# A change to a kernel

A Trainium2 kernel in raw Bass. Each change is traced through the code before it is run; then its result is given, and at the end why.

## The inputs

From the reference program:

~~~python
D_MODEL = 2048
BATCH = 1
SEQ = 512
DEPTH = 1
D_HEAD = 64
N_ATTN_HEADS = D_MODEL // 256
D_VALUE = 2 * D_HEAD
ATTN_WIDTH = N_ATTN_HEADS * D_VALUE
CONV_WIDTH = D_MODEL // 2
CONV_SIZE = 3
Q_BLOCK = 128
ROPE_THETA = 10000.0
NORM_EPS = 1e-5
DEEPNORM_ALPHA = (2.0 * DEPTH) ** 0.25
DEEPNORM_BETA = (8.0 * DEPTH) ** -0.25
SEG_WIDTHS = (ATTN_WIDTH, ATTN_WIDTH, ATTN_WIDTH, ATTN_WIDTH,
              CONV_WIDTH, CONV_WIDTH, CONV_WIDTH, CONV_WIDTH,
              D_MODEL, D_MODEL)
IN_WIDTH = sum(SEG_WIDTHS)
SEG_SPLITS = tuple(int(v) for v in np.cumsum(SEG_WIDTHS)[:-1])
kernel_name = "hybrid_diffattn_shortconv_gated_deepnorm"
_drawn_inputs = setup_inputs
def setup_inputs(seed: int = 0) -> dict:
    key = jax.random.key(seed)
    ks = jax.random.split(key, 20)
    f32 = jnp.float32
    L, D = DEPTH, D_MODEL
    nrm = lambda k, shape: jax.random.normal(k, shape, f32)
    x = nrm(ks[0], (BATCH, SEQ, D))
    c = nrm(ks[1], (BATCH, D))
    positions = jnp.broadcast_to(jnp.arange(SEQ, dtype=jnp.int32), (BATCH, SEQ))
    w_mod = nrm(ks[2], (L, D, 3 * D)) * (0.2 * D ** -0.5)
    b_mod = nrm(ks[3], (L, 3 * D)) * 0.02
    col_scale = jnp.concatenate([
        jnp.full((w,), DEEPNORM_BETA if i in (2, 6) else 1.0, f32)
        for i, w in enumerate(SEG_WIDTHS)])
    w_in = nrm(ks[4], (L, D, IN_WIDTH)) * (D ** -0.5) * col_scale
    lq1 = nrm(ks[5], (L, D_HEAD)) * 0.1
    lk1 = nrm(ks[6], (L, D_HEAD)) * 0.1
    lq2 = nrm(ks[7], (L, D_HEAD)) * 0.1
    lk2 = nrm(ks[8], (L, D_HEAD)) * 0.1
    subln_gain = 1.0 + 0.02 * nrm(ks[9], (L, D_VALUE))
    conv_w = nrm(ks[10], (L, CONV_SIZE, CONV_WIDTH)) * (CONV_SIZE ** -0.5)
    w_proj_a = nrm(ks[11], (L, ATTN_WIDTH, D)) * (DEEPNORM_BETA * ATTN_WIDTH ** -0.5)
    w_proj_b = nrm(ks[12], (L, CONV_WIDTH, D)) * (DEEPNORM_BETA * CONV_WIDTH ** -0.5)
    w_out = nrm(ks[13], (L, D, D)) * (DEEPNORM_BETA * D ** -0.5)
    ln_gain = 1.0 + 0.02 * nrm(ks[14], (L, D))
    ln_bias = 0.02 * nrm(ks[15], (L, D))
    return {"x": x, "c": c, "positions": positions, "w_mod": w_mod, "b_mod": b_mod,
            "w_in": w_in, "lambda_q1": lq1, "lambda_k1": lk1, "lambda_q2": lq2,
            "lambda_k2": lk2, "subln_gain": subln_gain, "conv_w": conv_w,
            "w_proj_a": w_proj_a, "w_proj_b": w_proj_b, "w_out": w_out,
            "ln_gain": ln_gain, "ln_bias": ln_bias}
def setup_inputs(seed=0):
    import zlib
    import numpy as np
    out = dict(_drawn_inputs(seed))
    spreads = {}
    factors = {'b_mod': 8.0,
     'lambda_q1': 200.0,
     'lambda_k1': 8.0,
     'lambda_q2': 8.0,
     'lambda_k2': 8.0,
     'subln_gain': 111.29,
     'conv_w': 4.026,
     'w_proj_a': 3.367,
     'w_proj_b': 4.109,
     'ln_gain': 21.425,
     'ln_bias': 21.331}
    for name, (base, spread) in spreads.items():
        noise = np.random.default_rng([zlib.crc32(name.encode()), seed]).standard_normal(out[name].shape)
        drawn = base * np.exp(spread * noise) if base else spread * noise
        out[name] = __import__('jax').numpy.asarray(drawn.astype(out[name].dtype))
    for name, factor in factors.items():
        out[name] = (out[name] * factor).astype(out[name].dtype)
    return out
~~~

## The kernel

This version passes the check below. Parts that the changes do not touch are left out, as marked.

~~~python
from contextlib import ExitStack
import numpy as np
import concourse.bass as bass
from concourse import mybir
F32 = mybir.dt.float32
F32R = mybir.dt.float32r
I32 = mybir.dt.int32
ALU = mybir.AluOpType
ACT = mybir.ActivationFunctionType
AX = mybir.AxisListType
P = 128
D = 2048
T = 512
KT = D // P
HEADS = 8
DH = 64
SEG = 1024
NT = T // P
COLS = 512
GATE_A, GATE_B = 8 * SEG, 8 * SEG + D
# ... lines 21 to 24 left out
RAW_START = 4
BASE = 1
GROUPS = 4
MOD_UNITS = 8
MOD_SLOTS = 4
MOD_STEPS = 4
LEAD = 3
SLOTS = 4
HC_HALVES, HC_BLOCKS = 16, 2
# ... lines 34 to 42 stand in the diff
PROB_AT = {3: 0, 2: 512, 0: 896, 1: 1024}
PACKED = 1280
C_IDENT, C_MASK, C_MEAN, C_FREQ, C_SIGN, C_ONE, C_WIDTH = 0, 128, 256, 384, 385, 386, 387
def constants():
# ... lines 47 to 56 left out
def decoder_block(nc, x, xT, cT, positions, w_mod, b_mod, b_cols, w_in, lams, gain, conv_w, w_tail,
                  ln_gain, ln_bias, consts, out):
    ctx = ExitStack()
    with ctx:
        def sb(name, shape, dt=F32, scope=None):
            return (scope or ctx).enter_context(nc.sbuf_tensor(name, shape, dt))
        def sem(name):
            return ctx.enter_context(nc.semaphore(name))
        raw = sb("raw", [P, 2, 4, COLS])
        w_hi = sb("w_hi", [P, SLOTS, 2, COLS], F32R)
        w_lo = sb("w_lo", [P, SLOTS, 2, COLS], F32R)
        act_hi = sb("act_hi", [P, KT, T], F32R)
        act_lo = sb("act_lo", [P, KT, T], F32R)
# ... lines 70 to 72 left out
        sin = sb("sin", [P, T])
        c_col = sb("c_col", [P, KT])
        b_col = sb("b_col", [P, 2 * KT])
        conv_col = sb("conv_col", [P, HEADS * 3])
# ... lines 77 to 83 stand in the diff
        row_max = sb("row_max", [P, 4])
        neg_max = sb("neg_max", [P, 8])
        row_sum = sb("row_sum", [P, 8])
        stats = sb("stats", [P, NT, D // COLS, 6])
        mean_var = sb("mean_var", [P, NT, 2])
        rstd = sb("rstd", [P, NT])
        def stage(name_shapes):
            scope = ExitStack()
            made = [sb(n, s, d, scope) for n, s, d in name_shapes]
            scope.close()
# ... lines 94 to 99 stand in the diff
            place.close()
        ln_g, ln_b = stage([("ln_g", [P, D], F32), ("ln_b", [P, D], F32)])
# ... lines 102 to 116 stand in the diff
                               ("y_lo", [P, HEADS, T], F32R)])
        res, x_tok = stage([("res", [P, NT, D], F32), ("x_tok", [P, NT, D], F32)])
        acc = ctx.enter_context(nc.psum_tensor("acc", [P, 4, COLS], F32))
        sc = ctx.enter_context(nc.psum_tensor("sc", [P, 3, 512], F32))
        misc = ctx.enter_context(nc.psum_tensor("misc", [P, 512], F32))
        ident = cst[:, C_IDENT:C_IDENT + P]
        mask = cst[:, C_MASK:C_MASK + P]
# ... lines 124 to 129 stand in the diff
        mod_landed = [sem(f"mod_landed{s}") for s in range(4)]
        mod_step = sem("mod_step")
        sum_clear = sem("sum_clear")
        mod_reduced = sem("mod_reduced")
# ... lines 134 to 138 left out
        u_lo_ready = sem("u_lo_ready")
        raw_landed = [sem("raw_landed0"), sem("raw_landed1")]
        hi_ready = sem("hi_ready")
        lo_ready = sem("lo_ready")
        half_done = sem("half_done")
        bank_full = [sem(f"bank_full{n}") for n in range(3)]
        bank_drained = [sem(f"bank_drained{n}") for n in range(4)]
# ... lines 146 to 153 left out
        scores_done = sem("scores_done")
# ... lines 155 to 158 left out
        pt_ready = sem("pt_ready")
        o_done = sem("o_done")
        o_drained = sem("o_drained")
        mean_done = sem("mean_done")
        rms_ready = sem("rms_ready")
        ya_done = sem("ya_done")
        yb_done = sem("yb_done")
# ... lines 166 to 168 left out
        h_split = sem("h_split")
        late_in = sem("late_in")
        step = sem("step")
        var_ready = sem("var_ready")
# ... lines 173 to 179 stand in the diff
            for g in range(GROUPS):
                if g >= 2:
                    pool.wait_ge(mod_reduced, g - 1)
                pool.memset(mod_sum[:, g % 2], 0.0).then_inc(sum_clear, 1)
            pool.wait_ge(u_lo_ready, KT)
            with pool.Fori(0, HEADS) as i:
                for m in range(4):
                    pool.wait_ge(gate_free, i * 4 + (m + 1))
                    pool.dma_start(gate_in[:, :],
                                   w_mod[bass.ds(i * (2 * P) + (m // 2) * P, P),
                                         2 * D + (m % 2) * (D // 2):2 * D + (m % 2 + 1) * (D // 2)]
# ... lines 191 to 197 stand in the diff
            sp.dma_start(b_col[:, :], b_cols).then_inc(small_in, 16)
# ... lines 199 to 204 stand in the diff
            def conv_unit(s, col, raw_slot):
                rows = w_in[s * 4 * P:(s + 1) * 4 * P, 4 * SEG:8 * SEG]
                quarter(rows, col, raw_slot)
            def quarter(rows, col, raw_slot):
                view = rows.rearrange("(k p) (g c) -> p k g c", p=P, g=4)
                for k in range(4):
                    sp.dma_start(raw[:, raw_slot, k, :].rearrange("p (g c) -> p g c", g=4),
                                 view[:, k, :, bass.ds(col, P)]).then_inc(raw_landed[raw_slot], 16)
            for g in range(GROUPS):
                for n in range(MOD_UNITS):
                    unit = g * MOD_UNITS + n
                    if unit >= MOD_SLOTS:
                        sp.wait_ge(mod_step, (unit + 1) * MOD_STEPS)
                    for part, first_col in enumerate((D, 0)):
                        cols = slice(first_col + g * COLS, first_col + (g + 1) * COLS)
                        rows = w_mod[n * 2 * P:(n + 1) * 2 * P, cols]
                        sp.dma_start(w_mod_in[:, unit % MOD_SLOTS, part],
                                     rows.rearrange("(k p) c -> p k c", p=P)
                                     ).then_inc(mod_landed[unit % MOD_SLOTS], 16)
                    if n == 3:
# ... lines 225 to 260 stand in the diff
                sp.dma_start(out[t * P:(t + 1) * P, cols], res[:, t, cols]).then_inc(stored, 16)
            sp.wait_ge(stored, 16 * 2 * NT)
        @block.scalar
# ... lines 264 to 307 stand in the diff
                    act.wait_ge(yb_done, i + BASE)
                    act.wait_ge(ya_done, i + BASE)
                    copy(plain[:, :], acc[:, n, :]).then_inc(bank_drained[n], 1)
# ... lines 311 to 326 stand in the diff
                    act.wait_ge(o_done, i + BASE)
                    copy(v_tok[:, :], misc[:, :]).then_inc(v_ready, 1)
                if s in (2, 4):
# ... lines 330 to 333 left out
                    for t in (3, 2, 0, 1):
                        b, c0 = SCORE_AT[t]
                        w = (t + 1) * P
                        e = act.activation(prob[:, PROB_AT[t]:PROB_AT[t] + w], sc[:, b, c0:c0 + w],
                                           ACT.Exp, bias=neg_max[:, 4 * m + t:4 * m + t + 1],
                                           scale=DH ** -0.5,
                                           accum_out=row_sum[:, 4 * m + t:4 * m + t + 1])
                    e.then_inc(exp_done, 1)
                if s == 6:
                    act.wait_ge(p_turned, i + 1 + BASE)
                    act.wait_ge(o_done, i + BASE)
                    copy(prob_t[:, 0:512], sc[:, 0, :])
                    copy(prob_t[:, 512:1024], sc[:, 1, :])
                    copy(prob_t[:, 1024:1280], sc[:, 2, 0:256]).then_inc(pt_ready, 1)
                if s == 7:
                    act.wait_ge(o_done, i + 1 + BASE)
                    act.wait_ge(ya_done, i + BASE)
                    copy(o_f[:, :], misc[:, :])
                    act.activation(o_sq[:, :], misc[:, :], ACT.Square).then_inc(o_drained, 1)
                    act.wait_ge(bank_full[0], i * 2 + 2)
                    act.wait_ge(yb_done, i + BASE)
# ... lines 355 to 378 stand in the diff
                        for n in range(4):
                            if n < 3:
                                act.wait_ge(bank_full[n], i * 2 + (A_BLOCK0 + 1))
# ... lines 382 to 389 stand in the diff
                    if s == 7:
                        act.wait_ge(y_split, 2 * HEADS)
                        for n in range(4):
                            act.wait_ge(h_ready, i * 4 + BASE)
                            if n < 3:
                                act.wait_ge(bank_full[n], i * 2 + (B_BLOCK0 + 1))
                            else:
                                act.wait_ge(half_done, i * MERGE_HALVES + (B0 + 8 + BASE))
                            act.activation(sig_b[:, n, :], acc[:, n, :], ACT.Sigmoid
                                           ).then_inc(bank_drained[n], 1)
                    if last and s > 7:
                        act.wait_ge(half_done, O0 - 4 + BASE)
                        for k in range(3 * (s - 8), 3 * (s - 8) + 3):
                            copy(act_hi[:, k, :], h[:, k, :]).then_inc(h_hi_ready, 1)
# ... lines 404 to 424 left out
        def _(dve):
            count = [0, 0]
            def own(ins):
                ins.then_inc(step, 1)
                count[1] += 1
            def settle(i=0, per=0):
                dve.wait_ge(step, i * per + (count[0] + count[1]))
            def close(per, times=1):
                assert per == count[1], (per, count)
                count[0] += per * times
# ... lines 435 to 442 stand in the diff
            dve.sem_inc(lo_ready, RAW_START)
# ... lines 444 to 450 stand in the diff
                for a in range(2):
                    for part in range(2):
                        e = MOD_STEPS * unit + 2 * a + part
# ... lines 454 to 456 left out
                        else:
                            dve.wait_ge(sum_clear, g + 1)
                        dve.scalar_tensor_tensor(dst, w_mod_in[:, unit % MOD_SLOTS, part, a, :],
# ... lines 460 to 465 stand in the diff
                dve.scalar_tensor_tensor(mod[:, KT + 4 * g:KT + 4 * g + 4], misc[:, 8 * g:8 * g + 4], 1.0,
                                         b_col[:, KT + 4 * g:KT + 4 * g + 4], ALU.add, ALU.add
                                         ).then_inc(mod_ready, 1)
            def u_lo(g):
                for k in range(4 * g, 4 * g + 4):
                    dve.wait_ge(u_ready, k + 1)
                    dve.tensor_tensor(act_lo[:, k, :], x_in[:, k, :], act_hi[:, k, :].bitcast(F32),
                                      ALU.subtract).then_inc(u_lo_ready, 1)
            for g in range(GROUPS):
                for n in range(MOD_UNITS):
# ... lines 476 to 489 stand in the diff
            own(dve.tensor_reduce(lam_dot[:, 0:1], lam_in[:, 0, :], AX.X, ALU.add))
            dve.tensor_reduce(lam_dot[:, 1:2], lam_in[:, 2, :], AX.X, ALU.add).then_inc(lam_sem, 1)
            ang, turns = gate[:, 0:T], gate[:, T:2 * T]
# ... lines 493 to 498 left out
            for table, shift in ((cos, 0.25), (sin, 0.0)):
# ... lines 500 to 505 left out
                for part in two_pi[1:]:
                    own(dve.scalar_tensor_tensor(table[:, :], turns, -part, table[:, :], ALU.mult, ALU.add))
                    settle()
                own(dve.tensor_scalar(table[:, :], table[:, :], shift * 2 * np.pi, 3.1415925, ALU.add, ALU.min))
# ... lines 510 to 516 stand in the diff
            own(dve.tensor_tensor(neg_lam[:, :], neg_lam[:, :], lam_exp[:, 0:1], ALU.subtract))
            own(dve.tensor_scalar(gain_col[:, :], gain_col[:, :], 1.0 - LAMBDA_INIT, None, ALU.mult))
            dve.wait_ge(sin_done, 2)
            own(dve.tensor_scalar(sin[:, :], sin[:, :], cst[:, C_SIGN:C_SIGN + 1], None, ALU.mult))
            dve.wait_ge(u_lo_ready, KT)
            own(dve.memset(prod[:, 0:2], 0.0))
# ... lines 523 to 529 stand in the diff
                    own(dve.tensor_tensor(turned[:, :], turned[:, :], sin[:, :], ALU.mult))
                    settle_hc()
                    dve.tensor_tensor(dst[:, :], plain[:, :], turned[:, :], ALU.add).then_inc(qk_ready, 1)
                dve.wait_ge(bank_drained[3], i * 2 + 1 + BASE)
# ... lines 534 to 538 left out
            def attend_and_convolve(i, s, settle_hc, base):
                if s % 2 == 1:
# ... lines 541 to 544 left out
                    dve.scalar_tensor_tensor(dst, gate_in[:, :], c_col[:, bass.ds(i * 2 + m // 2, 1)],
                                             dst, ALU.mult, ALU.add).then_inc(gate_free, 1)
                if s in (2, 4):
                    m = (s - 2) // 2
                    dve.wait_ge(scores_done, i * 2 + (m + 1 + BASE))
                    for t in range(NT):
                        b, c0 = SCORE_AT[t]
                        edge = sc[:, b, c0 + t * P:c0 + (t + 1) * P]
                        ins = dve.tensor_tensor(edge, edge, mask, ALU.min)
                    own(ins)
                    settle_hc()
                    for t in range(NT):
                        b, c0 = SCORE_AT[t]
# ... lines 558 to 580 left out
                if s == 7:
# ... lines 582 to 611 left out
                    dve.tensor_tensor(ya[:, bass.ds(i, 1), :].rearrange("p a t -> p (a t)"),
                                      o_f[:, :], z_a[:, :], ALU.mult).then_inc(ya_done, 1)
# ... lines 614 to 621 left out
                rotate(i + 1, lambda: settle(i, HC_STEPS))
            close(HC_STEPS, HEADS - 1)
            for s in range(8):
# ... lines 625 to 658 stand in the diff
                dve.tensor_tensor(act_lo[:, k, :], h[:, k, :], act_hi[:, k, :].bitcast(F32), ALU.subtract
                                  ).then_inc(h_split, 1)
            def merge_b(i, last=False):
                for s in range(MERGE_HALVES):
# ... lines 663 to 666 left out
                for n in range(4):
                    if n < 3:
                        dve.wait_ge(bank_full[n], i * 2 + (B_BLOCK0 + 2))
                    else:
                        dve.wait_ge(half_done, i * MERGE_HALVES + (B0 + MERGE_HALVES + BASE))
                    dve.wait_ge(bank_drained[n], i * 2 + (B_BLOCK0 + 1 + BASE))
                    dve.tensor_tensor(sig_b[:, n, :], acc[:, n, :], sig_b[:, n, :], ALU.mult
                                      ).then_inc(bank_drained[n], 1)
# ... lines 675 to 711 left out
            for t in range(NT):
# ... lines 713 to 715 left out
                for n in range(2):
                    cols = slice(n * (D // 2), (n + 1) * (D // 2))
# ... lines 718 to 723 left out
                for n in range(2):
                    cols = slice(n * (D // 2), (n + 1) * (D // 2))
                    dve.scalar_tensor_tensor(res[:, t, cols], res[:, t, cols], rstd[:, t:t + 1],
                                             ln_b[:, cols], ALU.mult, ALU.add).then_inc(y_ready, 1)
        @block.tensor
        def _(pe):
            def three(dst, a_hi, a_lo, b_hi, b_lo, first, last):
                pe.matmul(dst, a_hi, b_hi, start=first, stop=False)
                pe.matmul(dst, a_hi, b_lo, start=False, stop=False)
# ... lines 733 to 739 stand in the diff
                    for kk in range(2):
                        k = 2 * at + kk
                        cols = slice(n * P, (n + 1) * P)
                        ends = at == 0 and kk == 0, at == n_halves - 1 and kk == 1
                        if tokens:
                            ins = three(acc[:, n, :], m_hi[:, k, cols], m_lo[:, k, cols],
                                        w_hi[:, slot, kk, :], w_lo[:, slot, kk, :], *ends)
                        else:
                            ins = three(acc[:, n, :], w_hi[:, slot, kk, cols], w_lo[:, slot, kk, cols],
                                        m_hi[:, k, :], m_lo[:, k, :], *ends)
                    if n == 3:
# ... lines 751 to 756 stand in the diff
            for g in range(GROUPS):
                pe.wait_ge(mod_step, (g + 1) * MOD_UNITS * MOD_STEPS + MOD_SLOTS * MOD_STEPS)
                for part in range(2):
                    for n in range(4):
                        at = 8 * g + 4 * part + n
# ... lines 762 to 770 stand in the diff
                    pe.wait_ge(o_drained, i + BASE)
                    for t in range(NT):
                        ins = pe.transpose(misc[:, t * P:(t + 1) * P], v_f[:, t * P:(t + 1) * P], ident)
                    ins.then_inc(v_turned, 1)
                    pe.wait_ge(pt_ready, i + BASE)
                    pe.wait_ge(rms_ready, i + BASE)
# ... lines 777 to 779 left out
                if s in (1, 3):
                    m = (s - 1) // 2
                    rows = slice(m * DH, (m + 1) * DH)
                    for t in range(NT):
                        b, c0 = SCORE_AT[t]
                        ins = pe.matmul(sc[:, b, c0:c0 + (t + 1) * P], q_f[rows, t * P:(t + 1) * P],
                                        k_f[rows, 0:(t + 1) * P], start=True, stop=True)
                    ins.then_inc(scores_done, 1)
                if s == 5:
                    pe.wait_ge(p_ready, i + 1 + BASE)
                    for j in range(NT):
                        b, c0 = SCORE_AT[3 - j]
                        for t in range(j, NT):
                            ins = pe.transpose(sc[:, b, c0 + (t - j) * P:c0 + (t - j + 1) * P],
                                               prob0[:, PROB_AT[t] + j * P:PROB_AT[t] + (j + 1) * P], ident)
                    ins.then_inc(p_turned, 1)
                if s == 6:
                    pe.wait_ge(v_ready, i + 1)
                    pe.wait_ge(pt_ready, i + 1 + BASE)
                    for j in range(NT):
                        a = PROB_AT[3 - j]
                        ins = pe.matmul(misc[:, j * P:T], v_tok[:, j * P:(j + 1) * P],
                                        prob_t[:, a:a + T - j * P], start=(j == 0), stop=(j == NT - 1))
                    ins.then_inc(o_done, 1)
                if s == 7:
                    pe.wait_ge(o_drained, i + 1 + BASE)
                    pe.matmul(sc[:, 2, :], mean_mat, o_sq[:, :], start=True, stop=True
                              ).then_inc(mean_done, 1)
            with pe.Fori(0, HEADS - 1) as i:
                for s in range(8):
                    half(HEAD0, i, HC_HALVES, s, 1, 2, s, 8, act_hi, act_lo)
                    attend(i, s)
                for s in range(8):
                    half(HEAD0, i, HC_HALVES, s + 8, 2, 2, s, 8, act_hi, act_lo)
# ... lines 814 to 827 stand in the diff
                        dst = misc[:, :] if n == 3 else sc[:, n, :]
                        ins = pe.matmul(dst, mean_mat, gate[:, n * 512:(n + 1) * 512], start=True, stop=True)
                    ins.then_inc(gate_reduced, 1)
# ... lines 831 to 837 left out
            for t in range(NT):
                for s in range(SLOTS, OUT_HALVES):
                    pe.wait_ge(lo_ready, O0 + last * OUT_HALVES + s + 1 + RAW_START)
                    for kk in range(2):
# ... lines 842 to 848 stand in the diff
                else:
                    ins.then_inc(half_done, SLOTS)
def kernel(x, c, positions, w_mod, b_mod, w_in, lambda_q1, lambda_k1, lambda_q2, lambda_k2,
# ... lines 852 to 873 left out
    ins, sent = {}, {}
# ... lines 875 to 877 left out
        ins[name] = nc.dram_tensor(f"in_{name}", v.shape, mybir.dt.from_np(v.dtype), kind="ExternalInput").ap()
# ... lines 879 to 882 left out
~~~

## The check

Each version is built for the chip and then run in the instruction-level simulator with its race detector on. The run must end, and the outputs must be finite and agree with the reference within bounds. A version can fail by a data race, a semaphore race, a deadlock, NaN or inf, wrong values, a read of memory that it has not written, or a refusal by the build. The simulator fills memory that was never written with NaN and refuses most reads of bytes that still belong to an earlier tile.

## Change 1, to the kernel above

~~~diff
--- before.py
+++ after.py
@@ -34,9 +34,13 @@
 MERGE_HALVES, MERGE_BLOCKS = 12, 2
 OUT_HALVES, OUT_BLOCKS = 8, 1
 MERGES = D // COLS
-HEAD0 = HC_HALVES // 2
-A0, A_BLOCK0 = HEADS * HC_HALVES, HEADS * HC_BLOCKS
-B0, B_BLOCK0 = A0 + MERGES * MERGE_HALVES, A_BLOCK0 + MERGES * MERGE_BLOCKS
+G_HALVES = 4
+HEAD0 = GROUPS * G_HALVES + 2
+G_TILES = 3
+A0, A_BLOCK0 = HEAD0 + HEADS * HC_HALVES - HC_HALVES // 2, HEADS * HC_BLOCKS
+A_END0 = A0 + (MERGES - 1) * MERGE_HALVES
+A_END_BLOCK = A_BLOCK0 + (MERGES - 1) * MERGE_BLOCKS
+B0, B_BLOCK0 = A_END0 + 4, A_END_BLOCK + 1
 O0, O_BLOCK0 = B0 + MERGES * MERGE_HALVES, B_BLOCK0 + MERGES * MERGE_BLOCKS
 HALVES = O0 + (D // COLS) * OUT_HALVES
 SCORE_AT = {3: (0, 0), 2: (1, 0), 0: (1, 384), 1: (2, 0)}
@@ -77,7 +81,6 @@
         gain_col = sb("gain_col", [P, 1])
         eps_col = sb("eps_col", [P, 1])
         mod = sb("mod", [P, 2 * KT])
-        lam_in = sb("lam_in", [P, 4, DH])
         lam_dot = sb("lam_dot", [P, 2])
         lam_exp = sb("lam_exp", [P, 2])
         neg_lam = sb("neg_lam", [P, 1])
@@ -94,6 +97,7 @@
             return made
         with ExitStack() as place:
             mod_sum = sb("mod_sum", [P, 2, 2, COLS], F32, place)
+            lam_in = sb("lam_in", [P, 4, DH], F32, place)
             place.close()
         with ExitStack() as place:
             sig_b = sb("sig_b", [P, 4, T], F32, place)
@@ -102,15 +106,16 @@
         yb = sb("yb", [P, HEADS, T])
         x_in, w_mod_in = stage([("x_in", [P, KT, T], F32),
                                 ("w_mod_in", [P, MOD_SLOTS, 2, 2, COLS], F32)])
-        (ya, gate_in, q_raw, q_rot, k_raw, k_rot, q_f, k_f, v_f, v_tok, z_a, e_a, prob0, prob1,
+        (sig_a, ya, gate_in, q_raw, q_rot, k_raw, k_rot, v_f, v_tok, z_a, e_a, prob0, prob1,
          prob_t, o_f, prod, mix) = stage([
-            ("ya", [P, HEADS, T], F32), ("gate_in", [P, D // 2], F32),
+            ("sig_a", [P, 4, T], F32), ("ya", [P, HEADS, T], F32), ("gate_in", [P, D // 2], F32),
             ("q_raw", [P, T], F32), ("q_rot", [P, T], F32), ("k_raw", [P, T], F32),
-            ("k_rot", [P, T], F32), ("q_f", [P, T], F32), ("k_f", [P, T], F32),
+            ("k_rot", [P, T], F32),
             ("v_f", [P, T], F32), ("v_tok", [P, T], F32), ("z_a", [P, T], F32),
             ("e_a", [P, T], F32), ("prob0", [P, PACKED], F32), ("prob1", [P, PACKED], F32),
             ("prob_t", [P, PACKED], F32), ("o_f", [P, T], F32), ("prod", [P, T + 2], F32),
             ("mix", [P, T], F32)])
+        q_f, k_f = prob_t[:, 0:T], prob_t[:, T:2 * T]
         cb_f, cc_f = prob1[:, 0:T], prob1[:, T:2 * T]
         z_b, e_b, o_sq, rms = q_raw, q_rot, k_raw, k_rot
         h, y_hi, y_lo = stage([("h", [P, KT, T], F32), ("y_hi", [P, HEADS, T], F32R),
@@ -124,6 +129,7 @@
         mean_mat = cst[:, C_MEAN:C_MEAN + P]
         one_col = cst[:, C_ONE:C_ONE + 1]
         small_in = sem("small_in")
+        c_in = sem("c_in")
         x_landed = sem("x_landed")
         bias_in = sem("bias_in")
         sums_clear = sem("sums_clear")
@@ -173,7 +179,7 @@
         std_ready = sem("std_ready")
         y_ready = sem("y_ready")
         stored = sem("stored")
-        SMALL = 7
+        SMALL = 6
         block = ctx.enter_context(nc.Block())
         @block.gpsimd
         def _(pool):
@@ -191,7 +197,7 @@
                                    ).then_inc(gate_landed, 16)
         @block.sync
         def _(sp):
-            sp.dma_start(c_col[:, :], cT).then_inc(small_in, 16)
+            sp.dma_start(c_col[:, :], cT).then_inc(c_in, 16)
             sp.dma_start(cst[:, :], consts).then_inc(small_in, 16)
             sp.dma_start(sin[:, :].bitcast(I32), positions.broadcast_to([P, T])).then_inc(small_in, 16)
             sp.dma_start(conv_col[:, :], conv_w).then_inc(small_in, 16)
@@ -199,6 +205,8 @@
             sp.dma_start(gain_col[:, :], gain).then_inc(small_in, 16)
             sp.dma_start(lam_in[:, :, :].rearrange("p a d -> p (a d)"),
                          lams.broadcast_to([P, 4 * DH])).then_inc(small_in, 16)
+            def wait_raw(i, per, u):
+                sp.wait_ge(lo_ready, i * (2 * per) + (2 * (u - 1) + RAW_START))
             def head_unit(s, col, raw_slot):
                 rows = w_in[s * 4 * P:(s + 1) * 4 * P, 0:4 * SEG]
                 quarter(rows, col, raw_slot)
@@ -225,36 +233,51 @@
                         sp.dma_start(x_in[:, 4 * g:4 * g + 4, :],
                                      xT[g * 4 * P:(g + 1) * 4 * P, :].rearrange("(k p) t -> p k t", p=P)
                                      ).then_inc(x_landed, 16)
-                    if n == 5:
-                        if g >= 2:
-                            sp.wait_ge(lo_ready, 2 * (g - 1) + RAW_START)
-                        head_unit(g, 0, g % 2)
-            def wait_raw(i, per, u):
-                sp.wait_ge(lo_ready, i * (2 * per) + (2 * (u - 1) + RAW_START))
+                    if n == 6:
+                        if g >= 1:
+                            wait_raw(0, 0, 2 * g)
+                        head_unit(g, 0, 0)
+                    if n == 7:
+                        if g >= 1:
+                            wait_raw(0, 0, 2 * g + 1)
+                        rows = w_in[g * 4 * P:(g + 1) * 4 * P, GATE_A:GATE_A + G_TILES * P]
+                        sp.dma_start(raw[:, 1, :, 0:G_TILES * P], rows.rearrange("(k p) c -> p k c", p=P)
+                                     ).then_inc(raw_landed[1], 64)
+            wait_raw(0, 0, 2 * GROUPS)
+            sp.dma_start(raw[:, 0, :, :].rearrange("p a (b c) -> p (a b) c", c=P),
+                         w_in[:, GATE_A + G_TILES * P:GATE_A + (G_TILES + 1) * P].rearrange(
+                             "(k p) c -> p k c", p=P)).then_inc(raw_landed[0], 64)
             with sp.Fori(0, HEADS - 1) as i:
                 for s in range(8):
-                    wait_raw(i, 8, 4 + s)
+                    unit = HEAD0 // 2 + s
+                    wait_raw(i, 8, unit)
                     if s < 4:
-                        conv_unit(s, i * P, s % 2)
+                        conv_unit(s, i * P, unit % 2)
                     else:
-                        head_unit(s - 4, i * P + P, s % 2)
+                        head_unit(s - 4, i * P + P, unit % 2)
             for s in range(4):
-                wait_raw(HEADS - 1, 8, 4 + s)
-                conv_unit(s, (HEADS - 1) * P, s % 2)
-            for first, gate_col, proj in ((A0 // 2, GATE_A, 4), (B0 // 2, GATE_B, 6)):
-                with sp.Fori(0, MERGES) as i:
-                    for s in range(6):
-                        w, r, c0 = (w_in, s, gate_col) if s < 4 else (w_tail, proj + s - 4, 0)
-                        rows = w[r * 4 * P:(r + 1) * 4 * P, bass.ds(i * COLS + c0, COLS)]
-                        wait_raw(i, 6, first + s)
-                        sp.dma_start(raw[:, s % 2], rows.rearrange("(k p) c -> p k c", p=P)
-                                     ).then_inc(raw_landed[s % 2], 64)
+                unit = HEAD0 // 2 + s
+                wait_raw(HEADS - 1, 8, unit)
+                conv_unit(s, (HEADS - 1) * P, unit % 2)
+            def plain_unit(w, r, col, i, per, unit):
+                wait_raw(i, per, unit)
+                sp.dma_start(raw[:, unit % 2], w[r * 4 * P:(r + 1) * 4 * P, bass.ds(col, COLS)].rearrange(
+                    "(k p) c -> p k c", p=P)).then_inc(raw_landed[unit % 2], 64)
+            with sp.Fori(0, MERGES - 1) as i:
+                for s in range(4):
+                    plain_unit(w_in, s, i * COLS + (GATE_A + COLS), i, 6, A0 // 2 + s)
+                for s in (4, 5):
+                    plain_unit(w_tail, s, i * COLS + COLS, i, 6, A0 // 2 + s)
+            for s in range(2):
+                plain_unit(w_tail, 4 + s, 0, 0, 0, A_END0 // 2 + s)
+            with sp.Fori(0, MERGES) as i:
+                for s in range(4):
+                    plain_unit(w_in, s, i * COLS + GATE_B, i, 6, B0 // 2 + s)
+                for s in (4, 5):
+                    plain_unit(w_tail, s + 2, i * COLS, i, 6, B0 // 2 + s)
             with sp.Fori(0, D // COLS) as i:
                 for s in range(4):
-                    rows = w_tail[s * 4 * P:(s + 1) * 4 * P, bass.ds(i * COLS, COLS)]
-                    wait_raw(i, 4, O0 // 2 + s)
-                    sp.dma_start(raw[:, s % 2], rows.rearrange("(k p) c -> p k c", p=P)
-                                 ).then_inc(raw_landed[s % 2], 64)
+                    plain_unit(w_tail, s, i * COLS, i, 4, O0 // 2 + s)
             for n in range(2 * NT):
                 t, cols = n // 2, slice((n % 2) * (D // 2), (n % 2 + 1) * (D // 2))
                 sp.wait_ge(y_ready, n + 1)
@@ -264,44 +287,39 @@
         def _(act):
             def copy(dst, src):
                 return act.activation(dst, src, ACT.Copy)
+            def round_raw(f, i, per):
+                unit = f // 2
+                act.wait_ge(raw_landed[unit % 2], i * (16 * per) + 64 * (unit // 2 + 1))
+                width = G_TILES * P if unit < 2 * GROUPS and unit % 2 else COLS
+                copy(w_hi[:, f % SLOTS, :, 0:width],
+                     raw[:, unit % 2, 2 * (f % 2):2 * (f % 2) + 2, 0:width]).then_inc(hi_ready, 1)
             def round_at(first, i, per, s):
                 act.wait_ge(half_done, i * per + (first + s - LEAD + BASE))
-                act.wait_ge(raw_landed[(s // 2) % 2], i * (16 * per) + 64 * (first // 4 + s // 4 + 1))
-                copy(w_hi[:, s % SLOTS], raw[:, (s // 2) % 2, 2 * (s % 2):2 * (s % 2) + 2]
-                     ).then_inc(hi_ready, 1)
-            for events in (o_drained, pt_ready, rms_ready):
-                act.sem_inc(events, BASE)
-            def round_first(f):
-                if f >= SLOTS:
-                    act.wait_ge(half_done, f - LEAD + BASE)
-                act.wait_ge(raw_landed[(f // 2) % 2], 64 * (f // 4 + 1))
-                copy(w_hi[:, f % SLOTS], raw[:, (f // 2) % 2, 2 * (f % 2):2 * (f % 2) + 2]
-                     ).then_inc(hi_ready, 1)
+                round_raw(first + s, i, per)
+            act.sem_inc(rms_ready, BASE)
             for g in range(GROUPS):
-                if g == 0:
-                    round_first(0)
-                    round_first(1)
+                for f in range(G_HALVES * g, G_HALVES * (g + 1)):
+                    if f < SLOTS:
+                        round_raw(f, 0, 0)
+                    else:
+                        round_at(f, 0, 0, 0)
                 act.wait_ge(mod_ready, g + 1)
                 act.wait_ge(x_landed, 16 * (g + 1))
                 for k in range(4 * g, 4 * g + 4):
                     args = dict(scale=mod[:, KT + k:KT + k + 1], bias=mod[:, k:k + 1])
                     act.activation(act_hi[:, k, :], x_in[:, k, :], ACT.Identity, **args)
                     act.activation(x_in[:, k, :], x_in[:, k, :], ACT.Identity, **args).then_inc(u_ready, 1)
-                if g + 1 < GROUPS:
-                    round_first(2 * g + 2)
-                    round_first(2 * g + 3)
-            for f in range(2 * GROUPS, 2 * GROUPS + LEAD - 1):
-                round_first(f)
+            round_at(HEAD0, 0, 0, -2)
+            round_at(HEAD0, 0, 0, -1)
             act.wait_ge(lam_sem, 1)
             act.activation(lam_exp[:, :], lam_dot[:, :], ACT.Exp).then_inc(lam_sem, 1)
             act.wait_ge(trig_ready, 1)
             act.activation(cos[:, :], cos[:, :], ACT.Sin).then_inc(sin_done, 1)
             act.wait_ge(trig_ready, 2)
             act.activation(sin[:, :], sin[:, :], ACT.Sin).then_inc(sin_done, 1)
-            round_first(2 * GROUPS + LEAD - 1)
             act.wait_ge(sums_clear, 1)
             act.dma_start(gate[0:1, :], b_mod[0:1, 2 * D:3 * D]).then_inc(bias_in, 16)
-            def drain_head(i):
+            def drain_head(i, z_done):
                 for n, (plain, turned) in enumerate(((q_raw, q_rot), (k_raw, k_rot))):
                     act.wait_ge(bank_full[n], i * 2 + 1)
                     act.wait_ge(qk_ready, i * 2 + BASE)
@@ -311,16 +329,16 @@
                 act.wait_ge(bank_full[2], i * 2 + 1)
                 act.wait_ge(v_turned, i + BASE)
                 copy(v_f[:, :], acc[:, 2, :]).then_inc(bank_drained[2], 1)
+                act.wait_ge(half_done, z_done)
+                copy(z_a[:, :], acc[:, 3, :])
+                act.activation(e_a[:, :], acc[:, 3, :], ACT.Exp, scale=-1.0
+                               ).then_inc(bank_drained[3], 1)
                 for n, (plain, turned) in enumerate(((q_raw, q_rot), (k_raw, k_rot))):
                     act.wait_ge(bank_drained[n], i * 2 + 1 + BASE)
                     for g in range(4):
                         to = g ^ 1
                         ins = copy(turned[32 * to:32 * to + 32, :], plain[32 * g:32 * g + 32, :])
                     ins.then_inc(qk_swapped, 1)
-                act.wait_ge(half_done, i * HC_HALVES + HEAD0 + BASE)
-                copy(z_a[:, :], acc[:, 3, :])
-                act.activation(e_a[:, :], acc[:, 3, :], ACT.Exp, scale=-1.0
-                               ).then_inc(bank_drained[3], 1)
             def attend_and_convolve(i, s):
                 if s == 2:
                     act.wait_ge(v_turned, i + 1 + BASE)
@@ -355,24 +373,32 @@
                     copy(cb_f, acc[:, 0, :]).then_inc(bank_drained[0], 1)
                     act.wait_ge(bank_full[1], i * 2 + 2)
                     copy(cc_f, acc[:, 1, :]).then_inc(bank_drained[1], 1)
-                    act.wait_ge(half_done, i * HC_HALVES + HC_HALVES + BASE)
+                    act.wait_ge(half_done, i * HC_HALVES + (HEAD0 + 8 + BASE))
                     copy(z_b[:, :], acc[:, 3, :])
                     act.activation(e_b[:, :], acc[:, 3, :], ACT.Exp, scale=-1.0
                                    ).then_inc(bank_drained[3], 1)
                     act.wait_ge(mean_done, i + 1)
                     act.activation(rms[:, :], sc[:, 2, :], ACT.Sqrt, bias=eps_col[:, 0:1]
                                    ).then_inc(rms_ready, 1)
-            drain_head(0)
+            drain_head(0, HEAD0 - 4 + BASE)
+            act.wait_ge(half_done, HEAD0 - 2 + BASE)
+            for n in range(G_TILES):
+                ins = act.activation(sig_a[:, n, :], sc[:, n, :], ACT.Sigmoid)
+            ins.then_inc(pt_ready, 1)
+            for s in range(LEAD):
+                round_at(HEAD0, 0, 0, s)
+            act.wait_ge(half_done, HEAD0 + BASE)
+            act.activation(sig_a[:, G_TILES, :], misc[:, :], ACT.Sigmoid).then_inc(o_drained, 1)
             with act.Fori(0, HEADS - 1) as i:
                 for s in range(HC_HALVES):
                     round_at(HEAD0, i, HC_HALVES, s + LEAD)
                     if s < 8:
                         attend_and_convolve(i, s)
-                drain_head(i + 1)
+                drain_head(i + 1, i * HC_HALVES + (HEAD0 + HC_HALVES + BASE))
             for s in range(8):
                 round_at(HEAD0, HEADS - 1, HC_HALVES, s + LEAD)
                 attend_and_convolve(HEADS - 1, s)
-            with act.Fori(0, MERGES) as i:
+            with act.Fori(0, MERGES - 1) as i:
                 for s in range(MERGE_HALVES):
                     round_at(A0, i, MERGE_HALVES, s + LEAD)
                     if s == 7:
@@ -382,8 +408,10 @@
                             else:
                                 act.wait_ge(half_done, i * MERGE_HALVES + (A0 + 8 + BASE))
                             act.wait_ge(y_split, HEADS)
-                            act.activation(h[:, bass.ds(i * 4 + n, 1), :].rearrange("p a t -> p (a t)"),
+                            act.activation(h[:, bass.ds(i * 4 + (4 + n), 1), :].rearrange("p a t -> p (a t)"),
                                            acc[:, n, :], ACT.Sigmoid).then_inc(bank_drained[n], 1)
+            for s in range(4):
+                round_at(A_END0, 0, 0, s + LEAD)
             def merge_b(i, last=False):
                 for s in range(MERGE_HALVES):
                     round_at(B0, i, MERGE_HALVES, s + LEAD)
@@ -435,8 +463,11 @@
                 count[1] = 0
             def lo_half(first, i, per, s):
                 dve.wait_ge(hi_ready, i * per + (first + s + 1))
-                ins = dve.tensor_tensor(w_lo[:, s % SLOTS], raw[:, (s // 2) % 2, 2 * (s % 2):2 * (s % 2) + 2],
-                                        w_hi[:, s % SLOTS].bitcast(F32), ALU.subtract)
+                f = first + s
+                width = G_TILES * P if f < GROUPS * G_HALVES and f // 2 % 2 else COLS
+                ins = dve.tensor_tensor(w_lo[:, f % SLOTS, :, 0:width],
+                                        raw[:, (f // 2) % 2, 2 * (f % 2):2 * (f % 2) + 2, 0:width],
+                                        w_hi[:, f % SLOTS, :, 0:width].bitcast(F32), ALU.subtract)
                 ins.then_inc(lo_ready, 1)
             for events in (qk_ready, ya_done, yb_done, p_ready, h_ready, *bank_drained):
                 dve.sem_inc(events, BASE)
@@ -444,7 +475,7 @@
             dve.sem_inc(mod_step, MOD_SLOTS * MOD_STEPS)
             dve.sem_inc(gate_free, 1)
             own(dve.memset(eps_col[:, :], EPS))
-            dve.wait_ge(small_in, 16 * SMALL)
+            dve.wait_ge(c_in, 16)
             def sum_unit(unit):
                 g, n = divmod(unit, MOD_UNITS)
                 dve.wait_ge(mod_landed[unit % MOD_SLOTS], 32 * (unit // MOD_SLOTS + 1))
@@ -460,6 +491,7 @@
                                                  c_col[:, 2 * n + a:2 * n + a + 1], dst,
                                                  ALU.mult, ALU.add).then_inc(mod_step, 1)
             def columns(g):
+                dve.wait_ge(small_in, 16 * SMALL)
                 dve.wait_ge(mod_reduced, g + 1)
                 four = slice(4 * g, 4 * g + 4)
                 own(dve.tensor_tensor(mod[:, four], misc[:, 8 * g + 4:8 * g + 8], b_col[:, four], ALU.add))
@@ -476,14 +508,17 @@
                     sum_unit(g * MOD_UNITS + n)
                     if g and n == 0:
                         columns(g - 1)
-                    if g and n == 3:
+                    if g and n == 1:
+                        for f in range(G_HALVES * (g - 1), G_HALVES * g):
+                            lo_half(0, 0, 0, f)
+                    if g and n == 2:
                         u_lo(g - 1)
-                lo_half(0, 0, 0, 2 * g)
-                lo_half(0, 0, 0, 2 * g + 1)
             columns(GROUPS - 1)
+            lo_half(HEAD0, 0, 0, -6)
+            lo_half(HEAD0, 0, 0, -5)
             u_lo(GROUPS - 1)
-            for f in range(2 * GROUPS, 2 * GROUPS + LEAD - 1):
-                lo_half(0, 0, 0, f)
+            for s in range(-4, 0):
+                lo_half(HEAD0, 0, 0, s)
             own(dve.tensor_tensor(lam_in[:, 0, :], lam_in[:, 0, :], lam_in[:, 1, :], ALU.mult))
             own(dve.tensor_tensor(lam_in[:, 2, :], lam_in[:, 2, :], lam_in[:, 3, :], ALU.mult))
             settle()
@@ -510,7 +545,8 @@
                 settle()
                 dve.tensor_scalar(table[:, :], table[:, :], -3.1415925, None, ALU.max).then_inc(trig_ready, 1)
             dve.memset(gate[:, :], 0.0).then_inc(sums_clear, 1)
-            lo_half(0, 0, 0, 2 * GROUPS + LEAD - 1)
+            for s in range(LEAD):
+                lo_half(HEAD0, 0, 0, s)
             dve.wait_ge(lam_sem, 2)
             own(dve.tensor_scalar(neg_lam[:, :], lam_exp[:, 1:2], -LAMBDA_INIT, None, ALU.add))
             settle()
@@ -523,7 +559,7 @@
             settle()
             HC_STEPS = 26
             def rotate(i, settle_hc):
-                dve.wait_ge(scores_done, i * 2 + BASE)
+                dve.wait_ge(o_done, i + BASE)
                 for n, (plain, turned, dst) in enumerate(((q_raw, q_rot, q_f), (k_raw, k_rot, k_f))):
                     dve.wait_ge(qk_swapped, i * 2 + n + 1)
                     own(dve.tensor_tensor(plain[:, :], plain[:, :], cos[:, :], ALU.mult))
@@ -625,34 +661,46 @@
                 lo_half(HEAD0, HEADS - 1, HC_HALVES, s + LEAD)
                 attend_and_convolve(HEADS - 1, s, settle, 0)
             close(count[1])
-            def split_y(y, done, first):
+            def split_y(y):
                 for k in range(HEADS):
                     own(dve.tensor_copy(y_hi[:, k, :], y[:, k, :]))
                 for k in range(HEADS):
                     dve.wait_ge(step, count[0] + count[1] - HEADS + 1 + k)
                     dve.tensor_tensor(y_lo[:, k, :], y[:, k, :], y_hi[:, k, :].bitcast(F32), ALU.subtract
                                       ).then_inc(y_split, 1)
+            def gate_a(first_tile, full, full3, stored_sigmoid=None):
+                for n in range(4):
+                    if n < 3:
+                        dve.wait_ge(bank_full[n], full)
+                    else:
+                        dve.wait_ge(half_done, full3)
+                    if stored_sigmoid is not None:
+                        dve.wait_ge(bank_drained[n], stored_sigmoid)
+                    tile = h[:, bass.ds(first_tile + n, 1), :].rearrange("p a t -> p (a t)")
+                    dve.tensor_tensor(tile, acc[:, n, :], tile, ALU.mult).then_inc(bank_drained[n], 1)
+            for s in range(2):
+                lo_half(A0, 0, 0, s + LEAD)
             dve.wait_ge(ya_done, HEADS + BASE)
-            split_y(ya, ya_done, 0)
+            split_y(ya)
             close(HEADS)
-            with dve.Fori(0, MERGES) as i:
+            for s in range(2, MERGE_HALVES):
+                lo_half(A0, 0, 0, s + LEAD)
+            gate_a(4, A_BLOCK0 + 2, A0 + MERGE_HALVES + BASE, A_BLOCK0 + 1 + BASE)
+            with dve.Fori(1, MERGES - 1) as i:
                 for s in range(MERGE_HALVES):
                     lo_half(A0, i, MERGE_HALVES, s + LEAD)
-                for n in range(4):
-                    if n < 3:
-                        dve.wait_ge(bank_full[n], i * 2 + (A_BLOCK0 + 2))
-                    else:
-                        dve.wait_ge(half_done, i * MERGE_HALVES + (A0 + MERGE_HALVES + BASE))
-                    dve.wait_ge(bank_drained[n], i * 2 + (A_BLOCK0 + 1 + BASE))
-                    tile = h[:, bass.ds(i * 4 + n, 1), :].rearrange("p a t -> p (a t)")
-                    dve.tensor_tensor(tile, acc[:, n, :], tile, ALU.mult).then_inc(bank_drained[n], 1)
+                gate_a(i * 4 + 4, i * 2 + (A_BLOCK0 + 2), i * MERGE_HALVES + (A0 + MERGE_HALVES + BASE),
+                       i * 2 + (A_BLOCK0 + 1 + BASE))
+            for s in range(4):
+                lo_half(A_END0, 0, 0, s + LEAD)
+            gate_a(0, B_BLOCK0, B0 + BASE)
             for n in range(4):
                 dve.wait_ge(gate_reduced, 1)
                 own(dve.tensor_scalar(gate[:, n * 512:(n + 1) * 512], misc[:, :] if n == 3 else sc[:, n, :],
                                       float(P), None, ALU.mult))
             dve.wait_ge(half_done, B0 + BASE)
             dve.wait_ge(yb_done, HEADS + BASE)
-            split_y(yb, yb_done, HEADS)
+            split_y(yb)
             close(4 + HEADS)
             def h_lo(k):
                 dve.wait_ge(h_hi_ready, k + 1)
@@ -733,7 +781,7 @@
                 return pe.matmul(dst, a_lo, b_hi, start=False, stop=last)
             def half(first, i, per, s, block0, blocks, at, n_halves, m_hi, m_lo, tokens=False):
                 pe.wait_ge(lo_ready, i * per + (first + s + 1 + RAW_START))
-                slot = s % SLOTS
+                slot = (first + s) % SLOTS
                 for n in range(4):
                     if at == 0:
                         pe.wait_ge(bank_drained[n], i * blocks + block0 + BASE)
@@ -751,6 +799,16 @@
                         ins.then_inc(half_done, 1)
                     elif at == n_halves - 1:
                         ins.then_inc(bank_full[n], 1)
+            def gate_half(g, a):
+                f = G_HALVES * g + 2 + a
+                pe.wait_ge(lo_ready, f + 1 + RAW_START)
+                for n in range(G_TILES):
+                    cols = slice(n * P, (n + 1) * P)
+                    for kk in range(2):
+                        k = 4 * g + 2 * a + kk
+                        ins = three(sc[:, n, :], w_hi[:, f % SLOTS, kk, cols], w_lo[:, f % SLOTS, kk, cols],
+                                    act_hi[:, k, :], act_lo[:, k, :], k == 0, k == KT - 1)
+                ins.then_inc(half_done, 1)
             for events in (v_turned, o_done, p_turned, scores_done, half_done):
                 pe.sem_inc(events, BASE)
             pe.wait_ge(small_in, 16 * SMALL)
@@ -762,9 +820,21 @@
                         ins = pe.matmul(misc[:, at:at + 1], mod_sum[:, g % 2, part, n * P:(n + 1) * P],
                                         one_col, start=True, stop=True)
                 ins.then_inc(mod_reduced, 1)
-                pe.wait_ge(u_lo_ready, 4 * g + 4)
-                for s in (2 * g, 2 * g + 1):
-                    half(0, 0, 0, s, 0, 0, s, 8, act_hi, act_lo)
+                for a in range(2):
+                    pe.wait_ge(u_lo_ready, 4 * g + 2 * a + 2)
+                    half(0, 0, 0, G_HALVES * g + a, 0, 0, 2 * g + a, 8, act_hi, act_lo)
+                for a in range(2):
+                    gate_half(g, a)
+            for a in range(2):
+                f = HEAD0 - 2 + a
+                pe.wait_ge(lo_ready, f + 1 + RAW_START)
+                tile_hi = w_hi[:, f % SLOTS].rearrange("p a (b c) -> p (a b) c", c=P)
+                tile_lo = w_lo[:, f % SLOTS].rearrange("p a (b c) -> p (a b) c", c=P)
+                for kk in range(8):
+                    k = 8 * a + kk
+                    ins = three(misc[:, :], tile_hi[:, kk, :], tile_lo[:, kk, :],
+                                act_hi[:, k, :], act_lo[:, k, :], k == 0, k == KT - 1)
+                ins.then_inc(half_done, 1)
             def attend(i, s):
                 if s == 1:
                     pe.wait_ge(bank_drained[2], i * 2 + 1 + BASE)
@@ -814,14 +884,17 @@
             for s in range(8):
                 half(HEAD0, HEADS - 1, HC_HALVES, s, 1, 2, s, 8, act_hi, act_lo)
                 attend(HEADS - 1, s)
-            for first, block0, n_split in ((A0, A_BLOCK0, HEADS), (B0, B_BLOCK0, 2 * HEADS)):
-                with pe.Fori(0, MERGES) as i:
+            for first, block0, n_split, times in ((A0, A_BLOCK0, HEADS, MERGES - 1),
+                                                  (B0, B_BLOCK0, 2 * HEADS, MERGES)):
+                with pe.Fori(0, times) as i:
                     for s in range(8):
                         half(first, i, MERGE_HALVES, s, block0, 2, s, 8, act_hi, act_lo)
                     pe.wait_ge(y_split, n_split)
                     for s in range(8, 12):
                         half(first, i, MERGE_HALVES, s, block0 + 1, 2, s - 8, 4, y_hi, y_lo)
                 if first == A0:
+                    for s in range(4):
+                        half(A_END0, 0, 0, s, A_END_BLOCK, 0, s, 4, y_hi, y_lo)
                     pe.wait_ge(gate_free, 4 * HEADS + 1)
                     pe.wait_ge(rms_ready, HEADS + BASE)
                     for n in range(4):
@@ -842,7 +915,7 @@
                         k = 2 * s + kk
                         cols = slice(t * P, (t + 1) * P)
                         ins = three(acc[:, t, :], act_hi[:, k, cols], act_lo[:, k, cols],
-                                    w_hi[:, s % SLOTS, kk, :], w_lo[:, s % SLOTS, kk, :],
+                                    w_hi[:, (O0 + s) % SLOTS, kk, :], w_lo[:, (O0 + s) % SLOTS, kk, :],
                                     False, s == OUT_HALVES - 1 and kk == 1)
                 if t < 3:
                     ins.then_inc(bank_full[t], 1)
~~~

### Trace

1. Hunks, in order.
- Constants: HEAD0 = 18, A0 = 18+128-8 = 138, A_END0 = 174, B0 = 178, O0 = 226; A_BLOCK0 = 16, A_END_BLOCK = 22, B_BLOCK0 = 23.
- `lam_in` moves behind `mod_sum` in a closed scope; `sig_a` is new, first in the attention stage; `q_f`, `k_f` become views of `prob_t`.
- `c_in` takes the `c_col` load; SMALL becomes 6.
- SP: gate-A units in raw slot 1, one 128-column unit, renumbered units, a short A end.
- ACT: `round_raw`, BASE of `pt_ready`/`o_drained` replaced by sigmoid increments, `z_a` drained earlier.
- DVE: `lo_half` widths and slots, new order, `rotate` waits `o_done`, `gate_a` added.
- PE: `gate_half` into `sc`, tile 3 into `misc`, A loop of three trips plus A_END, slots from `first + s`.

2. Space. Printed fixed tensors: raw, w_hi, w_lo, act_hi, act_lo 114688; sin 2048; small ones 956. Lines 70 to 72 are left out; uses suggest cst 1548, cos 2048, gate 8192. With yb 16384 that makes 145864. The stage is 8192+16384+4096+8192+8192+15360+2048+2056+2048 = 66568, against 65536 for `h`+`y_hi`+`y_lo`. Total 212432; the older form was 130504+16384+65536 = 212424. The growth is 8 bytes because `lam_in` (1024) left. Usable space is about 208 KiB (about 212,800), so about 400 bytes remain nominally; padding of small tensors could eat some, but it nearly cancels between versions.

3. Does `lam_in` collide? `mod_sum` takes 0..8K of that scope and `lam_in` 8..9K, under `yb` (16K). The `lam_in` reads end before `lam_sem` reaches 1, and DVE waits `lam_sem` 2 before the heads. Closed.

4. SMALL: cst, positions, conv, b_col, gain and lam make six. `c_col` is guarded by `dve.wait_ge(c_in, 16)`, and `columns` waits for `small_in` before `b_col`. Both covered.

5. Raw units. Group g holds halves 4g..4g+3: unit 2g in slot 0, 2g+1 in slot 1. SP's `wait_raw(0, 0, 2*g)` asks 4g+2, which is RAW_START 4 plus 4g-2 halves, the end of unit 2g-2. For 2g+1 it asks 4g+4, the end of unit 2g-1. Unit 8 asks 18, i.e. halves 0..13. Unit 9 asks 20, i.e. 16 halves. No raw slot is overwritten early. Landed counts: unit 6 expects 64*4, the fourth unit of slot 0; the first A unit 69 arrives as i=7, unit 13, 7*256+448 = 2240 = 35*64, and slot 1 holds units 1..69, 35 of them. A_END unit 88 expects 45 and slot 0 has 0..88, 45. Agreement throughout.

6. Can the start-up deadlock? DVE at g=1: n=0 `columns(0)`, n=1 lows 0..3, n=2 `u_lo(0)`. ACT has rounded 0..3 freely and made u(0). PE then runs halves 0..3; as they finish, ACT rounds 4 (half_done 2) through 7 (half_done 5). DVE g=2, n=1 waits those rounds, whose predecessors already have `u_lo(0)`. SP sends each group's n=0..6 mod units before its first raw wait, so DVE reaches n=1. Middle trip g=2 repeats this. Last: `columns(3)`, lows 12 and 13 (rounds needing halves 8, 9), `u_lo(3)`, lows 14..17; rounds 16, 17 need halves 12, 13, which need `u_lo(3)`, already issued by DVE before it waits. Then ACT reaches lam, trig and sums_clear, all issued by DVE before it waits for half 18. No cycle.

7. Widths: `unit < 2*GROUPS and unit % 2` selects 384 columns; PE's `gate_half` reads only n<3. Unit 8 is full width; its rearrangement gives k = 8a+kk in both DMA and PE. Slots: 138%4 = 2, and every side now uses f%4, with `per` 16, 12 and 8 all multiples of 4. The output loop's shown part uses `(O0 + s) % SLOTS`; lines 831 to 837 are left out.

8. PSUM. Tiles 0..2 accumulate in three separate `sc` banks, starting at k==0 only. Tile 3 overwrites `misc`: has DVE finished the mod columns? PE has passed `u_lo_ready` 16, which follows `mod_ready` 4, so yes. ACT reads `sc` after half_done 17 (16 halves) and `misc` after 19 (18 halves). PE's first attention writes wait `o_drained` and `pt_ready`, now raised by those very sigmoids. That keeps the engines off one bank, the collision that the Trainium skill's PSUM page says hardware does not arbitrate.

9. `sig_a` bytes 0..8K lie over `x_in` tiles 0..3; bank and half waits put all `u_lo` first. `q_raw` (28K), `gate_in` (24K) and `z_a` (40K) are likewise written after `u_lo_ready` 16 or the mod units.

10. `q_f`/`k_f` in `prob_t`. Could head i+1's rotation overwrite probabilities still being read? `dve.wait_ge(o_done, i + BASE)`, called with i+1, waits for head i's value matmul. Could ACT's `prob_t` copies overwrite q while scores read? They wait `p_turned`, which PE raises after both score steps; matmuls complete in order by the tensor-engine page. Ordered both ways.

11. `drain_head`: head 0 waits 15, halves 0..13, the last acc bank 3 half. Head i+1 waits i*16+35, the older value re-based. The old `z_a` readers are behind `ya_done`, awaited earlier in the same function.

12. Merge A. `h` tiles 4..7 lie over `ya` 8..16K; ACT waits `y_split` 8 first. `y_hi` at 32K now covers `o_sq` and `rms`: the chain mean_done, rms_ready, ya_done precedes `split_y`. DVE peels trip 0, then Fori(1,3) covers i=1,2: tiles 8..15. Full counts 18, 20, 22 match. A_END waits bank_drained 23 and fills block 23; `gate_a(0, B_BLOCK0, B0+BASE)` waits 23 and 179. Its one increment per bank gives 24 = B_BLOCK0+BASE for B. `split_y(yb)` waits half 178, past A_END's `y_hi` reads. DVE's two lows before `split_y(ya)` need only halves 137 and 138, so nothing circles. `close(HEADS)` and `close(4 + HEADS)` match 8 and 12.

13. Does anything write `h` tiles 0..3 under that name before `gate_a(0)`? No: they are read as the alias of `sig_a`, both at stage offset 0, both [512] fp32 per tile. The bytes are written by ACT, `ya` now starts at 8K, and all `h` writes before `gate_a(0)` start at tile 4. The values are exactly sigmoid of gate columns 0..511, multiplied by projection columns 0..511. Raw tensors here have no release, so byte identity carries the value; ordering runs through `pt_ready`/`o_drained` to PE and on to `bank_full`.

14. Weighing: no fault found. Residual risk lies in the space margin of about 400 bytes, the alias read, and left-out output lines. The riskiest new access is `h` tiles 0..3 holding `sig_a`, closed by placing `("sig_a", [P, 4, T], F32)` first and by the `first_tile` shift to 4. The forecast is a pass.

Verdict before the run: it passes the check (chance of passing: 83 in 100).

### Result

The version read memory that it had not written, or went out of bounds.

~~~text
RuntimeError: Attempt to read data for sbuf tensor h (id: 55) accessed memory that's potentially conflicting with
  - sig_a (line 66, 
~~~

## Trying a fix

The message, cut after "line 66,", reports a read through `h` of bytes that still belong to `sig_a`. Both tensors start at stage offset 0, so `h` tiles 0 to 3 and `sig_a` share 8192 bytes per partition. ACT writes the four sigmoids through `sig_a`; attention leaves these bytes alone. Every printed merge-A write to `h` starts at tile 4, so `gate_a(0, B_BLOCK0, B0 + BASE)` is the first to read tiles 0 to 3, as `tile`, without an earlier write through `h`. Byte identity, on which step 13 relied, does not transfer ownership. The repair must write and read the sigmoid through one tensor. Writing through `h` at both activations leaves `gate_a` uniform, while `sig_a` still reserves the bytes. `q_f` and `k_f` are views of `prob_t` itself, so they lack this slip.

~~~diff
--- before.py
+++ after.py
@@ -384,10 +384,10 @@
             act.wait_ge(half_done, HEAD0 - 2 + BASE)
             for n in range(G_TILES):
-                ins = act.activation(sig_a[:, n, :], sc[:, n, :], ACT.Sigmoid)
+                ins = act.activation(h[:, n, :], sc[:, n, :], ACT.Sigmoid)
             ins.then_inc(pt_ready, 1)
             for s in range(LEAD):
                 round_at(HEAD0, 0, 0, s)
             act.wait_ge(half_done, HEAD0 + BASE)
-            act.activation(sig_a[:, G_TILES, :], misc[:, :], ACT.Sigmoid).then_inc(o_drained, 1)
+            act.activation(h[:, G_TILES, :], misc[:, :], ACT.Sigmoid).then_inc(o_drained, 1)
             with act.Fori(0, HEADS - 1) as i:
                 for s in range(HC_HALVES):
~~~

Both sigmoid writes now make the bytes belong to `h`, the name under which `gate_a` reads them. Addresses, counts, waits and the space total stay as they were, and `ya` still starts at 8192. The bytes were `x_in` tiles 0 to 3, whose last reads precede the sigmoids. The remaining risk is a fault after `gate_a(0)`, in merge B or the output, that the stop hid; recounted block counts 23 and 24 agree there. A pass is likely. Chance of passing: 85 in 100.

The patched version passed the check.

The run confirms that writing and reading through `h` satisfies the check and that the check finds no later fault behind the stop; the patched version was not run on a chip. Addresses, values and waits are unchanged, so the patch only quiets the check, and no overlap is given up. The cause's "Every printed merge-A write to `h` starts at tile 4" is too wide: `gate_a(0, B_BLOCK0, B0 + BASE)` writes tiles 0 to 3 itself.

## Why change 1 failed

The deciding rule is in the check's own text: the simulator "refuses most reads of bytes that still belong to an earlier tile". Before the change, ACT's A loop wrote each sigmoid to `h` tile `i * 4 + n`, from tile 0 on, and DVE read it back under that name.

On a chip (not run) the code shows the right sigmoids at that address. ACT's writes reach DVE through `pt_ready` and `o_drained`, then PE, then `bank_full` and `half_done`. Only the checker objects.

The trace in hindsight. Step 13 went wrong. It found the exact access, "they are read as the alias of `sig_a`", and closed it with "Raw tensors here have no release, so byte identity carries the value". That assumed the checker looks at addresses and values alone.

The printed check and the two separate `stage` calls were enough to decide the case before the run. Step 14 rightly named this access as the riskiest, but repeated the error by taking equal offsets as its closure.

The arithmetic of step 13 holds: both offsets are equal and the four tiles coincide. The unit counts of step 5 (35 and 45) and the bank counts of step 12 (23 and 24) also hold.

To carry over. When a change keeps a value across two overlaid raw tensors, check that each read goes through the tensor, or a view of the tensor, through which those bytes were last written; equal offsets and values do not satisfy this simulator's ownership check.
